# A change to a kernel

A Trainium2 kernel in raw Bass. Each change is traced through the code before it is run; then its result is given, and at the end why.

## The inputs

From the reference program:

~~~python
D_MODEL = 1024
BATCH = 1
SEQ = 256
DEPTH = 2
N_META = 16
CHUNK = 128
PAD = CHUNK - N_META
EPS = 1e-6
NEG_INF = -1e30
D_FF = 2816
FOX_HEADS = 8
FOX_DIM = 64
FOX_W = FOX_HEADS * FOX_DIM
GDN_HEADS = 4
GDN_DK = 128
GDN_DV = 128
GDN_CONV = 4
GDN_QKW = GDN_HEADS * GDN_DK
GDN_VW = GDN_HEADS * GDN_DV
GDN_QKV = 2 * GDN_QKW + GDN_VW
HYB_SIZES = (FOX_W, FOX_W, FOX_W, FOX_HEADS, GDN_QKV, GDN_HEADS, GDN_HEADS, GDN_VW)
HYB_IN = 3 * FOX_W + FOX_HEADS + GDN_QKV + 2 * GDN_HEADS + GDN_VW
MIX_W = FOX_W + GDN_VW
RWKV_HEAD = 64
RWKV_HEADS = D_MODEL // RWKV_HEAD
RWKV_DECAY_LORA = 64
RWKV_A_LORA = 64
RWKV_GATE_LORA = 160
RWKV_GN_EPS = 64e-5
_first_inputs = first_inputs
_narrow_inputs = first_inputs
ATTN_HEADS = 8
HEAD_DIM = 64
ATTN_W = ATTN_HEADS * 2 * HEAD_DIM
Q_BLOCK = 128
LRU_W = D_MODEL
LRU_BLOCKS = 8
LRU_BW = LRU_W // LRU_BLOCKS
LRU_C = 8.0
CONV_W = 4
N_BRANCH = 2
IN_COLS = 3 * ATTN_W + 2 * LRU_W + N_BRANCH * D_MODEL
PEER_HEADS = 8
N_KEYS = 128
def setup_inputs(seed=0):
    out = dict(first_inputs(seed))
    for name, value in second_inputs(seed + 1).items():
        if name != "x":
            out[name + "_2"] = value
    return out
def setup_inputs(seed=0):
    import zlib
    import numpy as np
    out = dict(_drawn_inputs(seed))
    spreads = {}
    factors = {'lambda_qk_2': 3.553,
     'subln_g_2': 29.877,
     'conv_b_2': 6.587,
     'gate_a_b_2': 23.674,
     'gate_x_b_2': 22.879}
    for name, (base, spread) in spreads.items():
        noise = np.random.default_rng([zlib.crc32(name.encode()), seed]).standard_normal(out[name].shape)
        drawn = base * np.exp(spread * noise) if base else spread * noise
        out[name] = __import__('jax').numpy.asarray(drawn.astype(out[name].dtype))
    for name, factor in factors.items():
        out[name] = (out[name] * factor).astype(out[name].dtype)
    return out
~~~

## The kernel

This version passes the check below. Parts that the changes do not touch are left out, as marked.

~~~python
import itertools
import math
from collections import namedtuple
from contextlib import ExitStack, contextmanager
import numpy as np
import concourse.bass as bass
from concourse import mybir
F32 = mybir.dt.float32
U32 = mybir.dt.uint32
ALU = mybir.AluOpType
ACT = mybir.ActivationFunctionType
AX = mybir.AxisListType.X
P = 128
D = 1024
KD = D // P
# ... lines 16 to 37 left out
EXTRA = 2 * REGION
# ... lines 39 to 59 left out
def constant(cst, name, rows=slice(None), first=0, n=None):
# ... lines 61 to 89 left out
    for name, first, heads, wide, value in (("sel", ROW_F, FOX_H, P, -8.0), ("sel_g64", ROW_A, GDN_H, C, 1.0),
                                            ("sel", ROW_A, GDN_H, P, 1.0), ("sel", ROW_B, GDN_H, P, 1.0),
                                            ("spread_one", 0, KD, P, 1.0), ("spread_two", 0, 2 * KD, P // 2, 1.0)):
# ... lines 93 to 114 left out
        self.n, self.shared = 0, ()
# ... lines 116 to 118 left out
def phase(nc, *names, shared=()):
    names = ("act_step", "dve_step", "pool_step") + names
    first = SEMS[TURN.n % 2]
    used = range(first, first + len(names))
    assert len(names) <= SEMS[1] - SEMS[0]
    if set(shared) & set(TURN.shared):
        nc.all_engine_barrier()
    with ExitStack() as ctx:
        sems = {n: ctx.enter_context(nc.semaphore(n, num=k)) for n, k in zip(names, used)}
        with nc.Block() as block:
            yield block, named(**sems)
        nc.sync.sem_clear(used)
        for s in shared:
            nc.sync.sem_clear(s)
        TURN.n, TURN.shared = TURN.n + 1, tuple(shared)
class Weights:
    def __init__(self, nc, ctx):
        self.ring = ctx.enter_context(nc.sbuf_tensor("weight_ring", [P, RING], F32))
        self.landed = [[ctx.enter_context(nc.semaphore(f"weights_landed_{r}{s}")) for s in range(2)] for r in range(2)]
    def slot(self, region, s, wide):
        at = region * REGION + s * SLOT
        return self.ring[:, at:at + wide]
# ... lines 141 to 143 left out
    def rest(self, eng, region, tile, wide, count, tile_ready, per):
        with eng.Fori(1, count // 2) as i:
            for s in range(2):
                eng.wait_ge(tile_ready, (2 * i + s - 1) * per)
                eng.dma_start(self.slot(region, s, wide), tile(2 * i + s)).then_inc(self.landed[region][s], 16)
def vec(ctx_vec, name, first=0, n=None):
# ... lines 150 to 166 left out
    act.activation(rs, bank, ACT.Sqrt, bias=EPS, scale=1.0 / D).then_inc(S.root, 1)
# ... lines 168 to 170 left out
def head_sums(pe, cst, src, tiles, heads_per_tile, out, done):
    rows = KD * heads_per_tile
    for m in range(tiles):
        pick = constant(cst, ("pick_one", "pick_two")[heads_per_tile - 1], first=rows - heads_per_tile * (m + 1), n=rows)
        mm = pe.matmul(out[0:rows, :], pick, src[:, m, :], start=(m == 0), stop=(m == tiles - 1))
    mm.then_inc(done, 1)
# ... lines 177 to 182 left out
def gemm_pe(pe, w, region, count, halves, rhs, banks, ready, free, ktiles=KD, hidden=None, early=None):
# ... lines 184 to 201 left out
def first_block(nc, a, w, x, xn, norm, late_const, cst, vcs, psum, psum_all):
# ... lines 203 to 207 left out
    W2 = 2 * KD * P
# ... lines 209 to 217 left out
    def load_rest(sp, g, count, tile_ready, per, cleared=None):
# ... lines 219 to 228 left out
    PRODUCTS = 7
# ... lines 230 to 232 left out
        lo, hi = slice(0, hw), slice(hw, wide)
# ... lines 234 to 293 left out
                    def product(out, left, right, js, first, end, onto=False):
                        for j in js:
                            mm = pe.matmul(out, left(j), right(j), start=first and j == js[0], stop=end and j == js[-1], skip_group_check=onto)
                        mm.then_inc(S.products, 1)
# ... lines 298 to 645 left out
    def solve_dve(dve, S, step, c, groups, b, banks_of, beside=None):
# ... lines 647 to 680 left out
    def hybrid(g):
        banks = [b[:, 0:T] for b in psum]
        NZ = 24
        GATES_LATE = 4
        PADC = CONV - 1
        with ExitStack() as cx:
# ... lines 687 to 707 left out
                    def _(sp):
                        load_rest(sp, g, NZ // 2, S.tile_ready, 2)
                        for landed in w.landed[g % 2]:
                            sp.wait_ge(landed, 16 * (NZ // 4))
# ... lines 712 to 780 left out
            with ExitStack() as c2:
# ... lines 782 to 788 left out
                with ExitStack() as c3:
                    sb3 = lambda n, shape: c3.enter_context(nc.sbuf_tensor(n, shape, F32))
# ... lines 791 to 897 left out
                            def take_out(u):
                                hp, n = units[u]
                                t0, tn = TOK_TILES[n]
                                dve.wait_ge(S.fox_out, u + 1)
                                dve.tensor_copy(mixed[:, hp, t0:t0 + tn], fox_bank[:, 0:tn]).then_inc(S.fox_read, 1)
# ... lines 903 to 993 left out
                            def exps(u):
                                hp, n = units[u]
                                t0, tn = TOK_TILES[n]
                                act.wait_ge(S.shifted, u + 1)
                                for j in range(2):
                                    s = s_sb[0:tn, u % 3, j, 0:t0 + tn]
                                    last = act.activation(s, s, ACT.Exp, bias=st[0:tn, u % 2, 3, j:j + 1], scale=FOX_D ** -0.5)
                                last.then_inc(S.exps, 1)
# ... lines 1002 to 1071 left out
                        def _(sp):
                            load_rest(sp, g + 1, KD // 2, S.tile_ready, 2)
# ... lines 1074 to 1143 left out
                            def take_out(c):
                                act.wait_ge(S.o_product, c + 1)
                                act.activation(ot[:, pair(c), :], psum[c % 2][:, 0:2 * P].rearrange("p (g n) -> p g n", g=2), ACT.Copy).then_inc(S.o_read, 1)
# ... lines 1147 to 1255 left out
    def rwkv(g, kept, lora):
        banks = [b[:, 0:T] for b in psum]
        MU_R, MU_W, MU_K, MU_V, MU_A, MU_G = range(6)
        FALL = math.exp(-0.5)
        with ExitStack() as cx:
            sb = lambda n, shape, where=cx: where.enter_context(nc.sbuf_tensor(n, shape, F32))
# ... lines 1262 to 1277 left out
                    def _(sp):
                        load_rest(sp, g, KD // 2, S.k_ready, 2)
                        load_rest(sp, g + 1, KD // 2, S.v_ready, 2)
                        load_rest(sp, g + 2, KD // 2, S.r_ready, 2, cleared=(g + 1) % 2)
# ... lines 1282 to 1480 left out
            with ExitStack() as c3:
                yt = v
                with ExitStack() as c4:
# ... lines 1484 to 1490 left out
                    NT, X = (sb(f"rw_{name}", [P, n], c4) for name in ("NT", "X"))
                    NL = sb("rw_NL", [P, LEVELS - 1, n], c4)
                    XT = sb("rw_XT", [P, 2, n], c4)
# ... lines 1494 to 1601 left out
                            def take_out(c):
                                n = min(C, T - c * C)
                                act.wait_ge(S.y_out, c + 1)
                                act.activation(yt[:, :, c * C:c * C + n], bank7[:, :, 0:n], ACT.Copy).then_inc(S.y_read, 1)
# ... lines 1606 to 1735 left out
                with phase(nc, *NEXT_NORM, "sums", "centred", "y_squares", "variances", "y_root", "y_inverse", "y_spread", "y_ready", "tile_ready", "bank_free",
                           shared=w.landed[(g + 3) % 2]) as (block, S):
                    @block.sync
                    def _(sp):
                        load_rest(sp, g + 3, KD // 2, S.tile_ready, 2)
# ... lines 1741 to 1754 left out
                    def _(act):
                        for m in range(KD):
                            act.wait_ge(S.centred, m + 1)
                            act.activation(sq[:, m, :], yt[:, m, tail], ACT.Square).then_inc(S.y_squares, 1)
                        act.wait_ge(S.variances, 1)
                        act.activation(inverse, tail_banks[0][0:RWKV_H, :], ACT.Sqrt, bias=GN_EPS, scale=1.0 / RWKV_N).then_inc(S.y_root, 1)
                        squares_act(act, S, S.bank_free, 4, tail)
# ... lines 1762 to 1798 left out
T2 = SEQ
QT = T2 // P
AH, AD = 8, 64
LRU_C = 8.0
LN_EPS, RMS_EPS = 1e-5, 1e-6
ALPHA = (2.0 * DEPTH) ** 0.25
PH, NKEYS, TOPK = 8, 128, 16
# ... lines 1806 to 1815 left out
def constants2():
# ... lines 1817 to 1820 left out
    bias = np.where(rel[:, None, :] >= 0, -8.0 * slopes[None, :, None] * rel[:, None, :], 8 * NEG)
# ... lines 1822 to 1827 left out
def second_block(nc, a, w, h, scaled, spare, cst, psum, psum_all):
    with ExitStack() as ctx:
        vcs = ctx.enter_context(nc.sbuf_tensor("vec2_sb", [P, NV2], F32))
        cst2 = ctx.enter_context(nc.sbuf_tensor("const2_sb", [P, NCONST2], F32))
        small = ctx.enter_context(nc.sbuf_tensor("small2", [P, 8, KD], F32))
        lam = ctx.enter_context(nc.sbuf_tensor("lam", [P, 8], F32))
        rs2 = ctx.enter_context(nc.sbuf_tensor("rs2", [P, T2], F32))
# ... lines 1835 to 1842 left out
        arena = ctx.enter_context(nc.sbuf_tensor("expert_rows", [P, TOPK * 2 * D], F32))
        rows = arena[:, :].rearrange("p (j d) -> p j d", j=TOPK)
        def area(first, *shape):
            part = arena[:, first:first + math.prod(shape)]
            if len(shape) == 2:
                return part.rearrange("p (a b) -> p a b", a=shape[0])
            return part.rearrange("p (a b c) -> p a b c", a=shape[0], b=shape[1])
        banks = [b[:, 0:T2] for b in psum]
        W2 = 2 * KD * P
        def const(name):
            return constant(cst, name)
        def vec2(name, first=0, n=None):
# ... lines 1855 to 1857 left out
        alibi = cst2[:, CONST2["alibi"][0]:CONST2["alibi"][0] + AH * T2].rearrange("p (h k) -> p h k", h=AH)
        alpha = cst2[:, CONST2["alpha"][0]:CONST2["alpha"][0] + P]
        iota = cst2[:, CONST2["iota"][0]:CONST2["iota"][0] + TOPK]
        for l in range(DEPTH):
            tile = {n: (lambda i, n=n: a[n][l, i]) for n in ("w_in2", "br_attn", "br_lru", "w_out2", "peer_q")}
            with ExitStack() as mixer:
                NZ = 48
                NQK = 16
                late_tile = lambda i: a["w_in2"][l, NQK // 2 + i]
                PADC = 3
                z = area(0, NZ, PADC + T2)
                cuts = list(itertools.accumulate((NZ * (PADC + T2), QT * D, AH * T2)))
                v, oa, free = area(cuts[0], QT, D), area(cuts[1], AH, T2), cuts[2]
# ... lines 1871 to 1873 left out
                gr, gates = z[:, 24:32, PADC:], z[:, 32:48, PADC:]
                branch_at = (None, cuts[0], 16 * (PADC + T2), 0)
                branch_slot = lambda p: arena[:, branch_at[p]:branch_at[p] + W2] if p else w.ring[:, EXTRA:EXTRA + W2]
                with ExitStack():
                    wv = area(free, KD, D)
                    QK, KP, HALF, PRODUCTS = NQK // 2, KD // 2, T2 // 2, 7
                    lo, hi = slice(0, HALF), slice(HALF, T2)
                    beside = free + KD * D
                    wsum = arena[:, beside:beside + 2 * 4 * KP * P].rearrange("p (b s j m) -> p b s j m", b=2, s=4, j=KP)
                    beside += 2 * 4 * KP * P
                    tin = arena[:, beside:beside + 4 * KP * HALF].rearrange("p (s j t) -> p s j t", s=4, j=KP)
                    beside += 4 * KP * HALF
# ... lines 1886 to 1891 stand in the diff
                    quad = lambda p: [psum[4 * (p % 2) + i][:, 0:HALF] for i in range(4)]
                    with phase(nc, "extra", "products", "weight_sums", "input_sums", "copied", "second", "third", "fourth", "taken", "scaled_out", "vectors", "v_weights", "v_ready", "soft_exp", "soft_log", "lam_sums", "lam_exp",
                               "constants", "root", "h_ready", shared=w.landed[0]) as (block, S):
                        @block.sync
                        def _(sp):
                            sp.dma_start(vcs[:, :], a["vec2"][l]).then_inc(S.vectors, 16)
                            for p in range(2, QK):
                                if p >= 3:
                                    sp.wait_ge(S.products, PRODUCTS * (p - 2))
                                sp.dma_start(p_slot(p), tile["w_in2"](p)).then_inc(p_landed(S, p), 16)
                            w.first(sp, 1, late_tile, W2)
                        @block.scalar
                        def _(act):
                            if l == 0:
                                act.activation(rs2[:, :], psum[7][:, 0:T2], ACT.Sqrt, bias=EPS, scale=1.0 / D).then_inc(S.root, 1)
                            act.wait_ge(S.vectors, 16)
                            for p in range(QK):
                                act.wait_ge(S.products, PRODUCTS * p + 1)
# ... lines 1910 to 1928 left out
                        def _(pe):
                            def product(out, left, right, onto=False):
                                for j in range(KP):
                                    mm = pe.matmul(out, left(j), right(j), start=j == 0 and not onto, stop=j == KP - 1, skip_group_check=onto)
                                mm.then_inc(S.products, 1)
                            for p in range(QK):
                                bank, wt, ws = quad(p), raw(p), wsum[:, p % 2]
# ... lines 1936 to 1973 left out
                        def _(dve):
                            step = Steps(dve, S.dve_step)
                            def weight_sum(p, n):
                                wt, ws = raw(p), wsum[:, p % 2]
                                if n == 0:
                                    dve.wait_ge(p_landed(S, p), 16 * (p // 3 + 1))
                                    if p >= 2:
                                        dve.wait_ge(S.products, PRODUCTS * (p - 1))
                                if n in (1, 3):
                                    dve.wait_ge(S.weight_sums, 4 * p + 1 + n // 2)
# ... lines 1984 to 1994 stand in the diff
                                dve.wait_ge(S.copied, 2 * p + 1)
                                dve.tensor_tensor(part[:, U2, p % 2, :], part[:, P1, p % 2, :], quad(p)[2], ALU.add).then_inc(S.second, 1)
                            def third_part(p):
                                dve.wait_ge(S.products, PRODUCTS * p + 4)
                                dve.wait_ge(S.second, p + 1)
                                dve.tensor_tensor(part[:, U3, p % 2, :], part[:, U2, p % 2, :], quad(p)[3], ALU.add).then_inc(S.third, 1)
                            def take(p):
                                z1, z2 = z[:, 2 * p, PADC:], z[:, 2 * p + 1, PADC:]
                                dve.wait_ge(S.products, PRODUCTS * p + 5)
                                dve.tensor_copy(z1[:, lo], quad(p)[0]).then_inc(S.taken, 1)
                                dve.wait_ge(S.products, PRODUCTS * p + 6)
                                dve.tensor_tensor(z1[:, hi], part[:, U2, p % 2, :], quad(p)[1], ALU.add).then_inc(S.taken, 1)
                                dve.wait_ge(S.copied, 2 * p + 2)
                                dve.wait_ge(S.third, p + 1)
                                dve.tensor_tensor(z2[:, hi], part[:, U3, p % 2, :], part[:, P5, p % 2, :], ALU.add).then_inc(S.fourth, 1)
                                dve.wait_ge(S.products, PRODUCTS * p + 7)
                                dve.tensor_tensor(z2[:, lo], part[:, U2, p % 2, :], quad(p)[3], ALU.add).then_inc(S.taken, 1)
# ... lines 2012 to 2025 left out
                            for p in range(QK):
# ... lines 2027 to 2033 left out
                                if p:
                                    third_part(p)
                                if p + 1 < QK:
                                    weight_sum(p + 1, 3)
                                take(p)
                                if l == 0:
                                    scale_pair(p)
                                    if 2 <= p < 6:
                                        for m in (2 * p - 4, 2 * p - 3):
# ... lines 2043 to 2048 stand in the diff
                            step(dve.tensor_scalar(one, u, 0.0, None, ALU.is_equal))
                            step(dve.tensor_tensor(u, u, one, ALU.add))
                            step(dve.reciprocal(u, u))
                            step(dve.tensor_tensor(u, u, e, ALU.mult))
                            step(dve.tensor_tensor(u, u, ln, ALU.mult))
                            step(dve.tensor_tensor(one, one, e, ALU.mult))
                            step(dve.tensor_tensor(u, u, one, ALU.add))
                            step(dve.tensor_scalar(q, vec2("lambda"), -1.0, 0.0, ALU.mult, ALU.max))
                            step(dve.tensor_tensor(u, u, q, ALU.add))
# ... lines 2058 to 2060 left out
                            for n in range(2):
                                last = dve.tensor_tensor_reduce(lq[:, 2 * n, :], lq[:, 2 * n, :], lq[:, 2 * n + 1, :], 1.0, 0.0, ALU.mult, ALU.add, lam[:, n:n + 1])
                            last.then_inc(S.lam_sums, 1)
                            dve.wait_ge(S.lam_exp, 1)
                            step(dve.tensor_tensor(lam[:, 4:5], lam[:, 3:4], lam[:, 2:3], ALU.subtract))
                            step(dve.tensor_tensor(lam[:, 5:6], lam[:, 4:5], vec2("lam_init"), ALU.subtract))
                            for n in range(QT):
                                for half in range(2):
                                    dve.wait_ge(S.v_ready, 2 * n + half + 1)
                                    last = dve.tensor_copy(v[:, n, half * 512:(half + 1) * 512], psum[4 + 2 * n + half][:, :])
                            step(last)
                units = [(hp, n) for n in range(QT) for hp in range(AH // 2)]
                with ExitStack() as c1:
# ... lines 2074 to 2124 stand in the diff
                                for j in range(2):
# ... lines 2126 to 2136 stand in the diff
                                for j in range(2):
                                    hd = 2 * hp + j
# ... lines 2139 to 2222 stand in the diff
                    QUARTERS = [slice(k, k + 2) for k in range(0, KD, 2)]
                    with phase(nc, "o_spread", "o_scaled", "gate_sums", "gate_in", "gate_tanh", "decays", "mult_ready", "roots", "gelu",
                               "branch_gates", "branch_ready", "branch_read", shared=w.landed[0]) as (block, S):
                        branch_banks = banks[4:8]
                        @block.sync
                        def _(sp):
                            for p in range(3):
                                sp.dma_start(branch_slot(p), tile["br_lru"](p)).then_inc(branch_in[p], 16)
                            w.rest(sp, 0, tile["br_attn"], W2, KD // 2, S.branch_ready, 2)
                        @block.vector
                        def _(dve):
                            step = Steps(dve, S.dve_step)
                            def gate_branch(tiles):
                                for m in tiles:
                                    dve.wait_ge(S.branch_ready, m + 1)
                                    dve.tensor_tensor(z[:, 32 + m, PADC:], branch_banks[m % 4], z[:, 32 + m, PADC:], ALU.mult).then_inc(S.branch_read, 1)
# ... lines 2239 to 2300 left out
                        def _(act):
                            for n in range(2 * KD):
                                k, which = n // 2, n % 2
                                act.wait_ge(S.gate_sums, n + 1)
                                act.activation((mult, ig)[which][:, k, :], banks[n % 4], ACT.Sigmoid,
                                               bias=vec2(("gate_a_b", "gate_x_b")[which], k, 1)).then_inc(S.gate_in, 1)
# ... lines 2307 to 2319 left out
            with ExitStack() as experts:
                sb = lambda n, shape, dt=F32: experts.enter_context(nc.sbuf_tensor(f"{n}_{l}", shape, dt))
# ... lines 2322 to 2333 left out
                probs = sb("best_exp", [P, QT, TOPK])
# ... lines 2335 to 2350 left out
                with phase(nc, *names, "held", "dve_held", "found", "slot_free", "dotted", "gelus", "weights_ready", "diagonals", "shifted", "exps",
# ... lines 2352 to 2358 left out
                    landed = S[first:first + TOPK]
# ... lines 2360 to 2606 left out
                        def exps(u, n):
                            act.wait_ge(S.shifted, u + 1)
                            act.activation(probs[:, n, :], probs[:, n, :], ACT.Exp).then_inc(S.exps, 1)
# ... lines 2610 to 2837 left out
def tiles_of(wt, halves=1):
# ... lines 2839 to 2845 left out
    for c, (first, n) in enumerate(((0, 4), (4, 4), (8, 3))):
# ... lines 2847 to 2857 left out
    bias, alog = np.zeros((P, 1), hyb.dtype), np.zeros((P, 1), hyb.dtype)
# ... lines 2859 to 2913 left out
def program(nc, a, out):
    with ExitStack() as ctx:
        x = ctx.enter_context(nc.sbuf_tensor("x", [P, KD, T], F32))
        xn = ctx.enter_context(nc.sbuf_tensor("xn", [P, KD, T], F32))
        kept = ctx.enter_context(nc.sbuf_tensor("cst", [P, NKEPT], F32))
        w = Weights(nc, ctx)
        TURN.n, TURN.shared = 0, ()
        psum_all = ctx.enter_context(nc.psum_tensor("psum_all", [P, 8 * 512], F32))
        psum = [psum_all[:, n * 512:(n + 1) * 512] for n in range(8)]
        late_const = ctx.enter_context(nc.semaphore("late_const"))
        with ExitStack() as first:
            sb = lambda n, shape: first.enter_context(nc.sbuf_tensor(n, shape, F32))
# ... lines 2926 to 2931 left out
                def _(sp):
                    for half in range(2):
                        ks = slice(half * KD // 2, (half + 1) * KD // 2)
                        sp.dma_start(x[:, ks, :], a["x0"][:, ks, :]).then_inc(S.x_in, 16)
                    sp.dma_start(kept[:, 0:2 * P], a["const"][:, 0:2 * P]).then_inc(S.ones_in, 16)
                    w.first(sp, 0, lambda i: a["ffn_in"][0, i], 2 * KD * P)
                    sp.dma_start(kept[:, 2 * P:NKEPT], a["const"][:, 2 * P:NKEPT]).then_inc(late_const, 16)
                    sp.dma_start(early[:, :], a["const"][:, NKEPT:NCONST]).then_inc(late_const, 16)
                    sp.wait_ge(S.ones_in, 16)
                @block.scalar
                def _(act):
                    act.dma_start(vcs, a["vec"]).then_inc(S.vec_in, 16)
                    act.wait_ge(S.vec_in, 16)
                @block.vector
                def _(dve):
                    gain = vec(vcs, "ffn_norm", 0, KD)
                    dve.wait_ge(S.vec_in, 16)
                    dve.wait_ge(S.x_in, 16 * 2)
                    for m in range(KD):
                        dve.tensor_scalar(xn[:, m, :], x[:, m, :], gain[:, m:m + 1], None, ALU.mult).then_inc(S.scaled, 1)
                    dve.wait_ge(S.scaled, KD)
# ... lines 2953 to 2958 left out
            def _(sp):
                sp.dma_start(out, h).then_inc(S.stored, 16)
                sp.wait_ge(S.stored, 16)
# ... lines 2962 to 2976 left out
~~~

## The check

Each version is built for the chip and then run in the instruction-level simulator with its race detector on. The run must end, and the outputs must be finite and agree with the reference within bounds. A version can fail by a data race, a semaphore race, a deadlock, NaN or inf, wrong values, a read of memory that it has not written, or a refusal by the build. The simulator fills memory that was never written with NaN and refuses most reads of bytes that still belong to an earlier tile.

## Change 1, to the kernel above

~~~diff
--- before.py
+++ after.py
@@ -1886,6 +1886,7 @@
                     part = arena[:, beside:beside + 4 * 2 * HALF].rearrange("p (q b t) -> p q b t", q=4, b=2)
                     P1, P5, U2, U3 = range(4)
                     x_in = (h if l else scaled).rearrange("p (j e) t -> p j e t", e=2)
+                    x_late = h.rearrange("p (j e) t -> p j e t", e=2)
                     p_slot = lambda p: w.ring[:, EXTRA:EXTRA + W2] if p % 3 == 2 else w.slot(0, p % 3, W2)
                     raw = lambda p: p_slot(p).rearrange("p (h j e m) -> p h j e m", h=2, j=KP, e=2)
                     p_landed = lambda S, p: S.extra if p % 3 == 2 else w.landed[0][p % 3]
@@ -1984,11 +1985,13 @@
                                 one, two = ((wt[:, 1, :, 0, :], wt[:, 1, :, 1, :]), (ws[:, 0], wt[:, 0, :, 0, :]),
                                             (wt[:, 0, :, 0, :], wt[:, 1, :, 0, :]), (wt[:, 0, :, 1, :], ws[:, 1]))[n]
                                 dve.tensor_tensor(ws[:, n], one, two, ALU.subtract if n else ALU.add).then_inc(S.weight_sums, 1)
+                            def input_pair(x_, n):
+                                return ((x_[:, :, 0, hi], x_[:, :, 0, lo]), (x_[:, :, 1, hi], tin[:, 0]),
+                                        (x_[:, :, 1, hi], x_[:, :, 0, hi]), (x_[:, :, 1, lo], tin[:, 1]))[n]
                             def input_sum(n):
                                 if n in (1, 3):
                                     dve.wait_ge(S.input_sums, 1 + n // 2)
-                                one, two = ((x_in[:, :, 0, hi], x_in[:, :, 0, lo]), (x_in[:, :, 1, hi], tin[:, 0]),
-                                            (x_in[:, :, 1, hi], x_in[:, :, 0, hi]), (x_in[:, :, 1, lo], tin[:, 1]))[n]
+                                one, two = input_pair(x_in, n)
                                 dve.tensor_tensor(tin[:, n], one, two, ALU.subtract).then_inc(S.input_sums, 1)
                             def second_part(p):
                                 dve.wait_ge(S.products, PRODUCTS * p + 3)
@@ -2043,6 +2046,9 @@
                                             dve.tensor_tensor(h[:, m, :], scaled[:, m, :], rs2[:, :], ALU.mult).then_inc(S.h_ready, 1)
                             if l == 0:
                                 dve.wait_ge(S.scaled_out, QK)
+                                dve.wait_ge(S.h_ready, KD)
+                                for n in range(4):
+                                    step(dve.tensor_tensor(tin[:, n], *input_pair(x_late, n), ALU.subtract))
                             dve.wait_ge(S.soft_log, 1)
                             e, ln, u, one, q = (small[:, n, :] for n in range(5))
                             step(dve.tensor_scalar(u, e, 1.0, -1.0, ALU.add, ALU.add))
@@ -2074,51 +2080,93 @@
                     work = free + KD * T2
                     s_sb = area(work, 2, 4, T2)
                     pt = area(work + 8 * T2, 2, QT, P)
-                    st = area(work + 8 * T2 + 2 * QT * P, 4, 4)
-                    sc = lambda u: psum_all[:, (u % 2) * 1024:(u % 2 + 1) * 1024].rearrange("p (c k) -> p c k", c=4)
+                    st = area(work + 8 * T2 + 2 * QT * P, 2, 4, 4)
+                    sc = psum_all[:, 0:1024].rearrange("p (c k) -> p c k", c=4)
                     turn = lambda j, m: psum[4][:, (2 * j + m) * P:(2 * j + m + 1) * P]
-                    per_unit = (NZ - NQK) // 2 // len(units)
-                    late_bank = lambda t: psum[6 + t % 2]
-                    with phase(nc, "late_ready", "late_read", "scores", "added", "shifted", "exps", "probs", "turned", "turned_in", "attn_out", "attn_read", "o_squares", "o_sums",
-                               "o_root", "conv_step", shared=w.landed[1]) as (block, S):
+                    LATE = (NZ - NQK) // 2
+                    late_slot = lambda t: w.ring[:, EXTRA:EXTRA + W2] if t % 3 == 2 else w.slot(1, t % 3, W2)
+                    late_raw = lambda t: late_slot(t).rearrange("p (h j e m) -> p h j e m", h=2, j=KP, e=2)
+                    late_landed = lambda S, t: (S.extra if t % 3 == 2 else w.landed[1][t % 3], 16 * (t // 3 + 1))
+                    late_quad = [psum[b][:, 0:HALF] for b in (6, 7, 2, 3)]
+                    late_out = lambda t: (z[:, NQK + 2 * t, PADC:], z[:, NQK + 2 * t + 1, PADC:])
+                    with phase(nc, "extra", "products", "weight_sums", "copied", "second", "third", "fourth", "taken", "low_taken", "scores", "added", "shifted", "exps", "probs",
+                               "turned", "turned_in", "attn_out", "attn_read", "o_squares", "o_sums", "o_root", "conv_step", shared=w.landed[1]) as (block, S):
                         @block.sync
                         def _(sp):
-                            w.rest(sp, 1, late_tile, W2, (NZ - NQK) // 2, S.late_ready, 1)
+                            for t in range(2, LATE):
+                                if t >= 3:
+                                    sp.wait_ge(S.products, PRODUCTS * (t - 2))
+                                sp.dma_start(late_slot(t), late_tile(t)).then_inc(late_landed(S, t)[0], 16)
                             sp.dma_start(wg[:, :, :, :], a["lru_w"][l]).then_inc(lru_in, 16)
                             w.first(sp, 0, tile["br_attn"], W2)
+                        @block.gpsimd
+                        def _(pool):
+                            for t in range(LATE):
+                                wt, ws = late_raw(t), wsum[:, t % 2]
+                                pool.wait_ge(*late_landed(S, t))
+                                if t >= 2:
+                                    pool.wait_ge(S.products, PRODUCTS * (t - 1))
+                                pool.tensor_tensor(ws[:, 0], wt[:, 1, :, 0, :], wt[:, 1, :, 1, :], ALU.add).then_inc(S.weight_sums, 1)
+                                pool.wait_ge(S.weight_sums, 4 * t + 1)
+                                pool.tensor_tensor(ws[:, 1], ws[:, 0], wt[:, 0, :, 0, :], ALU.subtract).then_inc(S.weight_sums, 1)
+                                pool.tensor_tensor(ws[:, 2], wt[:, 0, :, 0, :], wt[:, 1, :, 0, :], ALU.subtract).then_inc(S.weight_sums, 1)
+                                pool.wait_ge(S.weight_sums, 4 * t + 2)
+                                pool.tensor_tensor(ws[:, 3], wt[:, 0, :, 1, :], ws[:, 1], ALU.subtract).then_inc(S.weight_sums, 1)
+                            pool.wait_ge(S.weight_sums, 4 * LATE)
                         @block.tensor
                         def _(pe):
-                            def late_part(t, half, ks):
-                                wt = w.slot(1, t % 2, W2).rearrange("p (h k m) -> p h k m", h=2, k=KD)
-                                for k in ks:
-                                    mm = pe.matmul(late_bank(t)[:, half * T2:(half + 1) * T2], wt[:, half, k, :], h[:, k, :],
-                                                   start=(k == 0), stop=(k == KD - 1))
-                                return mm
+                            def product(out, left, right, onto=False):
+                                for j in range(KP):
+                                    mm = pe.matmul(out, left(j), right(j), start=j == 0 and not onto, stop=j == KP - 1, skip_group_check=onto)
+                                mm.then_inc(S.products, 1)
                             def late_begin(t):
-                                pe.wait_ge(w.landed[1][t % 2], 16 * (t // 2 + 1))
-                                if t >= 2:
-                                    pe.wait_ge(S.late_read, t - 1)
-                            def late_product(t):
-                                late_begin(t)
-                                late_part(t, 0, range(KD))
-                                late_part(t, 1, range(KD)).then_inc(S.late_ready, 1)
+                                bank, wt, ws = late_quad, late_raw(t), wsum[:, t % 2]
+                                pe.wait_ge(*late_landed(S, t))
+                                if t:
+                                    pe.wait_ge(S.low_taken, t)
+                                product(bank[0], lambda j: wt[:, 0, j, 0, :], lambda j: x_late[:, j, 0, lo])
+                                pe.wait_ge(S.weight_sums, 4 * t + 1)
+                                if t:
+                                    pe.wait_ge(S.taken, 2 * t - 1)
+                                product(bank[1], lambda j: ws[:, 0, j, :], lambda j: tin[:, 0, j, :])
+                                pe.wait_ge(S.weight_sums, 4 * t + 2)
+                                if t:
+                                    pe.wait_ge(S.second, t)
+                                product(bank[2], lambda j: ws[:, 1, j, :], lambda j: tin[:, 1, j, :])
+                                pe.wait_ge(S.weight_sums, 4 * t + 3)
+                                if t:
+                                    pe.wait_ge(S.taken, 2 * t)
+                                product(bank[3], lambda j: ws[:, 2, j, :], lambda j: tin[:, 2, j, :])
+                            def late_onto(t):
+                                bank, wt, ws = late_quad, late_raw(t), wsum[:, t % 2]
+                                pe.wait_ge(S.copied, 2 * t + 1)
+                                product(bank[0], lambda j: wt[:, 0, j, 1, :], lambda j: x_late[:, j, 1, lo], onto=True)
+                                pe.wait_ge(S.copied, 2 * t + 2)
+                                pe.wait_ge(S.weight_sums, 4 * t + 4)
+                                product(bank[1], lambda j: ws[:, 3, j, :], lambda j: x_late[:, j, 1, hi], onto=True)
+                            def late_end(t):
+                                bank, wt = late_quad, late_raw(t)
+                                pe.wait_ge(S.third, t + 1)
+                                product(bank[3], lambda j: wt[:, 1, j, 1, :], lambda j: tin[:, 3, j, :], onto=True)
                             def score(u):
                                 hp, n = units[u]
                                 kn = (n + 1) * P
-                                if u >= 2:
-                                    pe.wait_ge(S.added, u - 1)
+                                if u:
+                                    pe.wait_ge(S.added, u)
                                 for half in range(2):
                                     q = slice(64 * half, 64 * half + 64)
                                     for j in range(2):
                                         hd = 2 * hp + j
-                                        o = sc(u)[:, 2 * half + j, 0:kn]
+                                        o = sc[:, 2 * half + j, 0:kn]
                                         mm = pe.matmul(o, z[q, hd, PADC + n * P:PADC + (n + 1) * P], z[q, 8 + hd, PADC:PADC + kn], start=True, stop=True)
                                 mm.then_inc(S.scores, 1)
                             score(0)
                             for u, (hp, n) in enumerate(units):
                                 if u + 1 < len(units):
                                     score(u + 1)
-                                late_product(per_unit * u)
+                                late_begin(2 * u)
+                                late_onto(2 * u)
+                                late_end(2 * u)
                                 pe.wait_ge(S.probs, u + 1)
                                 if u:
                                     pe.wait_ge(S.turned_in, u)
@@ -2126,11 +2174,10 @@
                                     for m in range(n + 1):
                                         mm = pe.transpose(turn(j, m), s_sb[:, u % 2, j, m * P:(m + 1) * P], ident)
                                 mm.then_inc(S.turned, 1)
+                                late_begin(2 * u + 1)
                                 if u + 1 < len(units):
-                                    late_product(per_unit * u + 1)
-                                else:
-                                    late_begin(per_unit * u + 1)
-                                    late_part(per_unit * u + 1, 0, range(0, 4))
+                                    late_onto(2 * u + 1)
+                                    late_end(2 * u + 1)
                                 pe.wait_ge(S.turned_in, u + 1)
                                 if u:
                                     pe.wait_ge(S.attn_read, u)
@@ -2139,84 +2186,136 @@
                                     for m in range(n + 1):
                                         mm = pe.matmul(psum[5][:, j * P:(j + 1) * P], v[:, m, hd * P:(hd + 1) * P], pt[:, j, m, :], start=(m == 0), stop=(m == n))
                                 mm.then_inc(S.attn_out, 1)
-                            last_late = per_unit * len(units) - 1
-                            late_part(last_late, 0, range(4, KD))
-                            pe.wait_ge(S.late_read, last_late)
+                            late_onto(LATE - 1)
+                            pe.wait_ge(S.turned_in, len(units))
                             pe.wait_ge(S.o_squares, len(units))
-                            head_sums(pe, cst, z[:, 0:AH, PADC:], AH, 1, banks[6], S.o_sums)
-                            late_part(last_late, 1, range(KD)).then_inc(S.late_ready, 1)
+                            head_sums(pe, cst, z[:, 0:AH, PADC:], AH, 1, banks[4], S.o_sums)
+                            late_end(LATE - 1)
                         @block.vector
                         def _(dve):
                             step = Steps(dve, S.dve_step)
                             conv_step = Steps(dve, S.conv_step)
                             taps = vec2("conv_w").rearrange("p (j k) -> p j k", j=4)
                             def conv(k):
-                                dve.wait_ge(S.late_read, k // 2 + 1)
+                                dve.wait_ge(S.low_taken, k // 2 + 1)
+                                dve.wait_ge(S.fourth, k // 2 + 1)
+                                dve.wait_ge(S.taken, 2 * (k // 2 + 1))
                                 conv_step(dve.tensor_scalar(xc[:, k, :], z[:, 16 + k, 0:T2], taps[:, 0, k:k + 1], vec2("conv_b", k, 1), ALU.mult, ALU.add))
                                 for j in range(1, 4):
                                     conv_step(dve.scalar_tensor_tensor(out=xc[:, k, :], in0=z[:, 16 + k, j:j + T2], scalar=taps[:, j, k:k + 1], in1=xc[:, k, :],
                                                                        op0=ALU.mult, op1=ALU.add))
-                            for u, (hp, n) in enumerate(units):
+                            def late_parts(t):
+                                bank, b = late_quad, t % 2
+                                dve.wait_ge(S.products, PRODUCTS * t + 3)
+                                dve.wait_ge(S.copied, 2 * t + 1)
+                                dve.tensor_tensor(part[:, U2, b, :], part[:, P1, b, :], bank[2], ALU.add).then_inc(S.second, 1)
+                                dve.wait_ge(S.products, PRODUCTS * t + 4)
+                                dve.wait_ge(S.second, t + 1)
+                                dve.tensor_tensor(part[:, U3, b, :], part[:, U2, b, :], bank[3], ALU.add).then_inc(S.third, 1)
+                            def late_take(t):
+                                bank, b = late_quad, t % 2
+                                z1, z2 = late_out(t)
+                                dve.wait_ge(S.products, PRODUCTS * t + 6)
+                                dve.tensor_tensor(z1[:, hi], part[:, U2, b, :], bank[1], ALU.add).then_inc(S.taken, 1)
+                                dve.wait_ge(S.third, t + 1)
+                                dve.wait_ge(S.copied, 2 * t + 2)
+                                dve.tensor_tensor(z2[:, hi], part[:, U3, b, :], part[:, P5, b, :], ALU.add).then_inc(S.fourth, 1)
+                                dve.wait_ge(S.products, PRODUCTS * t + 7)
+                                dve.tensor_tensor(z2[:, lo], part[:, U2, b, :], bank[3], ALU.add).then_inc(S.taken, 1)
+                            def add(u):
+                                hp, n = units[u]
                                 kn = (n + 1) * P
                                 s = s_sb[:, u % 2, :, 0:kn]
                                 dve.wait_ge(S.scores, u + 1)
                                 if u >= 2:
                                     dve.wait_ge(S.turned, u - 1)
                                 for c in range(4):
-                                    last = dve.tensor_tensor_reduce(s[:, c, :], sc(u)[:, c, 0:kn], alibi[:, 2 * hp + c % 2, T2 - kn:], 1.0, -3e38, ALU.add, ALU.max, st[:, 0, c:c + 1])
+                                    last = dve.tensor_tensor_reduce(s[:, c, :], sc[:, c, 0:kn], alibi[:, 2 * hp + c % 2, T2 - kn:], 1.0, -3e38, ALU.add, ALU.max, st[:, u % 2, 0, c:c + 1])
                                 last.then_inc(S.added, 1)
                                 dve.wait_ge(S.added, u + 1)
-                                dve.tensor_scalar(st[:, 3, :], st[:, 0, :], -AD ** -0.5, None, ALU.mult).then_inc(S.shifted, 1)
+                                dve.tensor_scalar(st[:, u % 2, 3, :], st[:, u % 2, 0, :], -AD ** -0.5, None, ALU.mult).then_inc(S.shifted, 1)
+                            def weigh(u):
+                                n = units[u][1]
+                                s, t = s_sb[:, u % 2, :, 0:(n + 1) * P], st[:, u % 2]
                                 dve.wait_ge(S.exps, u + 1)
-                                step(dve.tensor_reduce(st[:, 1, :], s, AX, ALU.add))
-                                step(dve.reciprocal(st[:, 2, :], st[:, 1, :]))
-                                step(dve.tensor_scalar(st[:, 2, 2:4], st[:, 2, 2:4], lam[:, 5:6], None, ALU.mult))
+                                step(dve.tensor_reduce(t[:, 1, :], s, AX, ALU.add))
+                                step(dve.reciprocal(t[:, 2, :], t[:, 1, :]))
+                                step(dve.tensor_scalar(t[:, 2, 2:4], t[:, 2, 2:4], lam[:, 5:6], None, ALU.mult))
                                 for j in range(2):
-                                    last = dve.tensor_scalar(s[:, 2 + j, :], s[:, 2 + j, :], st[:, 2, 2 + j:3 + j], None, ALU.mult)
+                                    last = dve.tensor_scalar(s[:, 2 + j, :], s[:, 2 + j, :], t[:, 2, 2 + j:3 + j], None, ALU.mult)
                                 step(last)
                                 for j in range(2):
-                                    last = dve.scalar_tensor_tensor(out=s[:, j, :], in0=s[:, j, :], scalar=st[:, 2, j:j + 1], in1=s[:, 2 + j, :],
+                                    last = dve.scalar_tensor_tensor(out=s[:, j, :], in0=s[:, j, :], scalar=t[:, 2, j:j + 1], in1=s[:, 2 + j, :],
                                                                     op0=ALU.mult, op1=ALU.add)
                                 last.then_inc(S.probs, 1)
+                            def take_out(u):
+                                hp, n = units[u]
+                                dve.wait_ge(S.attn_out, u + 1)
+                                dve.tensor_copy(oa[:, 2 * hp:2 * hp + 2, n * P:(n + 1) * P], psum[5][:, 0:2 * P].rearrange("p (j t) -> p j t", j=2)).then_inc(S.attn_read, 1)
+                            add(0)
+                            for u in range(len(units)):
+                                if u:
+                                    late_take(2 * u - 1)
+                                    take_out(u - 1)
+                                weigh(u)
+                                late_parts(2 * u)
+                                if u + 1 < len(units):
+                                    add(u + 1)
+                                late_take(2 * u)
                                 if 2 <= u < 6:
                                     conv(2 * u - 4)
                                     conv(2 * u - 3)
-                                dve.wait_ge(S.attn_out, u + 1)
-                                dve.tensor_copy(oa[:, 2 * hp:2 * hp + 2, n * P:(n + 1) * P], psum[5][:, 0:2 * P].rearrange("p (j t) -> p j t", j=2)).then_inc(S.attn_read, 1)
+                                late_parts(2 * u + 1)
+                            take_out(len(units) - 1)
+                            late_take(LATE - 1)
                             step(dve.tensor_tensor(lam[:, 6:7], vec2("subln_g"), vec2("one_minus"), ALU.mult))
                             dve.wait_ge(S.o_root, 1)
                             step(dve.reciprocal(rs2[0:AH, :], rs2[0:AH, :]))
                         @block.scalar
                         def _(act):
-                            def take_late(t):
-                                act.wait_ge(S.late_ready, t + 1)
-                                act.activation(z[:, NQK + 2 * t:NQK + 2 * t + 2, PADC:], late_bank(t).rearrange("p (h t) -> p h t", h=2), ACT.Copy).then_inc(S.late_read, 1)
+                            def copy_parts(t):
+                                act.wait_ge(S.products, PRODUCTS * t + 1)
+                                if t >= 2:
+                                    act.wait_ge(S.second, t - 1)
+                                act.activation(part[:, P1, t % 2, :], late_quad[0], ACT.Copy).then_inc(S.copied, 1)
+                                act.wait_ge(S.products, PRODUCTS * t + 2)
+                                if t >= 2:
+                                    act.wait_ge(S.fourth, t - 1)
+                                act.activation(part[:, P5, t % 2, :], late_quad[1], ACT.Copy).then_inc(S.copied, 1)
+                            def take_low(t):
+                                act.wait_ge(S.products, PRODUCTS * t + 5)
+                                act.activation(late_out(t)[0][:, lo], late_quad[0], ACT.Copy).then_inc(S.low_taken, 1)
+                            def exps(u):
+                                act.wait_ge(S.shifted, u + 1)
+                                for c in range(4):
+                                    s = s_sb[:, u % 2, c, 0:(units[u][1] + 1) * P]
+                                    last = act.activation(s, s, ACT.Exp, bias=st[:, u % 2, 3, c:c + 1], scale=AD ** -0.5)
+                                last.then_inc(S.exps, 1)
                             def head_squares(u):
                                 hp, n = units[u]
                                 act.wait_ge(S.attn_read, u + 1)
                                 act.activation(z[:, 2 * hp:2 * hp + 2, PADC + n * P:PADC + (n + 1) * P], oa[:, 2 * hp:2 * hp + 2, n * P:(n + 1) * P],
                                                ACT.Square).then_inc(S.o_squares, 1)
+                            exps(0)
                             for u, (hp, n) in enumerate(units):
-                                kn = (n + 1) * P
-                                act.wait_ge(S.shifted, u + 1)
-                                for c in range(4):
-                                    s = s_sb[:, u % 2, c, 0:kn]
-                                    last = act.activation(s, s, ACT.Exp, bias=st[:, 3, c:c + 1], scale=AD ** -0.5)
-                                last.then_inc(S.exps, 1)
+                                copy_parts(2 * u)
                                 if u:
                                     head_squares(u - 1)
-                                take_late(per_unit * u)
+                                take_low(2 * u)
+                                if u + 1 < len(units):
+                                    exps(u + 1)
                                 act.wait_ge(S.turned, u + 1)
                                 if u:
                                     act.wait_ge(S.attn_out, u)
                                 act.activation(pt[:, :, 0:n + 1, :], psum[4][:, :].rearrange("p (j m t) -> p j m t", j=2, m=2)[:, :, 0:n + 1, :],
                                                ACT.Copy).then_inc(S.turned_in, 1)
+                                copy_parts(2 * u + 1)
                                 if u + 1 < len(units):
-                                    take_late(per_unit * u + 1)
+                                    take_low(2 * u + 1)
                             head_squares(len(units) - 1)
+                            take_low(LATE - 1)
                             act.wait_ge(S.o_sums, 1)
-                            act.activation(rs2[0:AH, :], banks[6][0:AH, :], ACT.Sqrt, bias=RMS_EPS, scale=1.0 / P).then_inc(S.o_root, 1)
-                            take_late(per_unit * len(units) - 1)
+                            act.activation(rs2[0:AH, :], banks[4][0:AH, :], ACT.Sqrt, bias=RMS_EPS, scale=1.0 / P).then_inc(S.o_root, 1)
                 with ExitStack() as c2:
                     ig = z[:, 0:KD, PADC:]
                     th = z[:, KD:2 * KD, PADC:]
~~~

### Trace

1. The diff, hunk by hunk.
- `x_late`: `h` viewed as even/odd k-tiles.
- `input_pair` is factored out of `input_sum`.
- For l == 0, `tin[:, 0..3]` is rebuilt from `h` after `S.h_ready >= KD`.
- Attention phase: `st` doubles; `sc` shrinks to banks 0-1; the late tiles (LATE = 16) become seven products in banks 6, 7, 2, 3 with three weight slots; 22 semaphore names.
- GpSimd writes `wsum`.
- PE, DVE and ACT loops are rewritten around `part`, `tin`, `wsum`; `head_sums` moves to bank 4.

2. Arena layout. `free` = 48·259 + 2048 + 2048 = 16528. `wv` ends at 24720, `wsum` (4096) at 28816, `tin` (2048) at 30864, `part` (1024) at 31888, of 32768. In the attention phase `work` = 18576, `s_sb` ends at 20624, `pt` at 21136, `st` (32) at 21168. Nothing reaches 24720. Any other area of `c1` is defined in left-out lines. `area(first, 2, 4, 4)` takes the three-dim branch.

3. Semaphore count. `phase` adds three names. The attention phase goes from 15 + 3 = 18 to 22 + 3 = 25, against `assert len(names) <= SEMS[1] - SEMS[0]`. `SEMS` is left out. The first phase has 20 + 3 = 23. The expert phase declares TOPK = 16 `landed` semaphores and ten more printed names, 29 with the three steps, if `landed` lies among its names as `S[first:first + TOPK]` suggests. That would cover 25.

4. Rebuild of `tin`. Is PE still reading `tin`? `take(7)` waits `S.products >= 56` earlier in the DVE stream, which covers all products. `h` is written for p = 2..5, m = 0..7, eight increments, matching KD. `step` is defined in left-out lines; its use between dependent operations elsewhere marks it as increment and wait, which orders n = 1 behind n = 0. For l = 1, `x_in` is `h` already.

5. Weight slots. `w.first` loads t = 0, 1. Slot t % 3 with wait 16·(t//3+1): t = 3 waits `landed[1][0] >= 32`, t = 5 waits `extra >= 32`, t = 15 waits `landed[1][0] >= 96` after loads 0, 3, 6, 9, 12, 15. The DMA for t waits `products >= 7(t-2)`, all products of t-3. GpSimd's reads of tile t-3 are covered through PE: product 6 waits `weight_sums >= 4t+4`. One DMA is in flight per semaphore.

6. GpSimd. Operands are SBUF only, as GpSimd needs. The overwrite of `ws` waits `products >= 7(t-1)`, the end of tile t-2. Can `weight_sums >= 4t+2` be met by `ws[:, 2]` instead of `ws[:, 1]`? The Trainium skill, GPSIMD Engine Reference, says each core works its own 16 partitions in turn and an instruction completes when all eight cores are done. Each core finishes `ws[:, 1]` first, so count 4t+2 implies it. The final wait is 64 = 4·16.

7. Product numbering. Order per tile: 1 bank[0], 2 bank[1], 3 bank[2], 4 bank[3], 5 onto bank[0], 6 onto bank[1], 7 onto bank[3]. Readers wait +1 (P1), +2 (P5), +3, +4, +5 (`take_low`), +6, +7, matching `take(p)`. Overwrites: bank[0] waits `low_taken >= t`, bank[1] `taken >= 2t-1`, bank[2] `second >= t`, bank[3] `taken >= 2t`. Onto writes wait `copied` 2t+1, 2t+2 and `third >= t+1`. Each quadrant has its own bank, so no `start` clears another group's bits.

8. Reuse of `part`. ACT rewrites P1 after `second >= t-1` and P5 after `fourth >= t-1`, both tile t-2. DVE rewrites U2 for tile t after `products >= 7t+3`; PE passed `taken >= 2t-1` before product 2, which is past the increment 2t-2 of tile t-2's last U2 read. The `third` read of t-2 is covered by `late_end(t-2)`. U3 is rewritten after product 4, behind `taken >= 2t`, and `fourth` of t-2 is reached via ACT's P5 wait and `copied >= 2t` at `late_onto(t-1)` only for t-3; for t-2 it precedes the `taken` increments in DVE's queue, which the Trainium skill, PSUM — Partial Sum Buffer, states is strict FIFO. In `late_take`, U2 was awaited by `second >= t+1`.

9. Deadlock, unit 0. PE: score(0); score(1) needs `added` 1 from add(0). late_begin(0) needs GpSimd only. late_onto(0) needs `copied`: ACT runs exps(0), then copy_parts(0). late_end(0) needs `third` 1: DVE runs weigh(0), then late_parts(0). `probs` 1 is already given, so the transposes run. late_begin(1) needs `low_taken` 1 and `taken` 1, 2: DVE does add(1) (scores 2 present), then late_take(0). late_onto(1) needs copy_parts(1): ACT passes exps(1), `turned` 1, the `pt` copy. late_parts(1) gives `third` 2, and `attn_out` 1 follows.

10. Deadlock, unit 1 to the end. score(2) needs `added` 2, given. late_begin(2) needs take_low(1) and late_take(1), whose products 12 to 14 are issued. add(2) waits `turned >= 1`, given. ACT's head_squares(0) follows take_out(0). At u = 2, conv(0) waits tile 0 counts; conv(7) at u = 5 waits tile 3. At u = 7, PE runs late_begin(15), the attention matmuls, late_onto(15); DVE does late_parts(15), take_out(7); ACT does head_squares(7), take_low(15); PE does `head_sums`, late_end(15); late_take(15) gets 112 = 7·16. No cycle appears.

11. Scores, `st` and `s_sb`. score(u) waits `added >= u`, attached to the last reduce of add(u-1). add(u+1) writes `st[:, (u+1)%2, 3]` after weigh(u) waited `exps >= u+1`, so exps(u-1) is done. It writes `s_sb` after `turned >= u`. Row 0 of that slot was read by the `shifted` instruction of u-1, covered by the same `exps` chain.

12. Bank 4 and `z`. `head_sums` waits `turned_in >= 8`, so ACT's reads of bank 4 are over; its first matmul has `start`. head_squares(u-1) writes q columns read by score(u-1), ordered through `attn_read`; score(u+1) uses another head pair or token block. `psum[5]` keeps `attn_read >= u`. The removed `late_read` waits are replaced in `conv` by three waits covering all four quarters. DVE's later `step` on `lam` and its wait for `S.o_root` follow the phase's last writes to `z`, unlike the removed final `take_late`; the block exit is in unseen code.

13. Values. `weight_sum`'s four pairs equal GpSimd's, and the combinations equal `take(p)`. With a = wt[0,e0], b = wt[0,e1], z1 lo = a·x0lo + b·x1lo, as required. The first phase's product lines are left out.

14. Forecast. No fault certain on every schedule was found. Possible ones, in order: the semaphore assert of step 3, then the race detector's view of the same-engine pairs in steps 6 and 8. The riskiest new access is product 7 onto bank[3] against DVE's read, closed by `pe.wait_ge(S.third, t + 1)`. The version should pass.

Verdict before the run: it passes the check (chance of passing: 70 in 100).

### Result

The version passed the check. It also gave the right result on a Trainium2 chip.

## Why change 1 passed

A near version failed with a data race:

~~~text
PsumBankConflict: PSUM bank conflict (core 0): Activation READ(psum_all) and the earlier PE WRITE(psum_all) both use PSUM bank 6, partitions 0-31, and nothing orders them: the earlier instruction is PE instruction #7382 and engine Activation is only synchronized with PE instructions through #7378.
Prior Instruction I-17590 :  PE Matmult out=[dt.float32@psum_all_set+3200:[[4096, 128], [1, 128]]] in=[dt.float32@expert_rows_set+29200:[[32768, 128], [1, 128]], dt.float32@expert_rows_set+25104:[[32768, 128], [1, 128]]] start_tensor_calc=False stop_tensor_calc=True tile_size=(128, 128) tile_position=(0, 0)  update:S[products]++1
[cut]
~~~

From that version to this one (the hunks that bear on the fault; 6 others are left out):

~~~diff
--- before.py
+++ after.py
@@ -2082,5 +2082,5 @@
                     pt = area(work + 8 * T2, 2, QT, P)
                     st = area(work + 8 * T2 + 2 * QT * P, 2, 4, 4)
-                    sc = lambda u: psum_all[:, (u % 2) * 1024:(u % 2 + 1) * 1024].rearrange("p (c k) -> p c k", c=4)
+                    sc = psum_all[:, 0:1024].rearrange("p (c k) -> p c k", c=4)
                     turn = lambda j, m: psum[4][:, (2 * j + m) * P:(2 * j + m + 1) * P]
                     LATE = (NZ - NQK) // 2
@@ -2088,5 +2088,5 @@
                     late_raw = lambda t: late_slot(t).rearrange("p (h j e m) -> p h j e m", h=2, j=KP, e=2)
                     late_landed = lambda S, t: (S.extra if t % 3 == 2 else w.landed[1][t % 3], 16 * (t // 3 + 1))
-                    late_quad = lambda t: [psum[6 + t % 2][:, i * HALF:(i + 1) * HALF] for i in range(4)]
+                    late_quad = [psum[b][:, 0:HALF] for b in (6, 7, 2, 3)]
                     late_out = lambda t: (z[:, NQK + 2 * t, PADC:], z[:, NQK + 2 * t + 1, PADC:])
                     with phase(nc, "extra", "products", "weight_sums", "copied", "second", "third", "fourth", "taken", "low_taken", "scores", "added", "shifted", "exps", "probs",
@@ -2116,42 +2116,47 @@
                         @block.tensor
                         def _(pe):
-                            def product(out, left, right, first=False):
+                            def product(out, left, right, onto=False):
                                 for j in range(KP):
-                                    mm = pe.matmul(out, left(j), right(j), start=first and j == 0, stop=j == KP - 1, skip_group_check=True)
+                                    mm = pe.matmul(out, left(j), right(j), start=j == 0 and not onto, stop=j == KP - 1, skip_group_check=onto)
                                 mm.then_inc(S.products, 1)
                             def late_begin(t):
-                                bank, wt, ws = late_quad(t), late_raw(t), wsum[:, t % 2]
+                                bank, wt, ws = late_quad, late_raw(t), wsum[:, t % 2]
                                 pe.wait_ge(*late_landed(S, t))
-                                if t >= 2:
-                                    pe.wait_ge(S.taken, 2 * (t - 1))
-                                    pe.wait_ge(S.low_taken, t - 1)
-                                product(bank[0], lambda j: wt[:, 0, j, 0, :], lambda j: x_late[:, j, 0, lo], first=True)
+                                if t:
+                                    pe.wait_ge(S.low_taken, t)
+                                product(bank[0], lambda j: wt[:, 0, j, 0, :], lambda j: x_late[:, j, 0, lo])
                                 pe.wait_ge(S.weight_sums, 4 * t + 1)
+                                if t:
+                                    pe.wait_ge(S.taken, 2 * t - 1)
                                 product(bank[1], lambda j: ws[:, 0, j, :], lambda j: tin[:, 0, j, :])
                                 pe.wait_ge(S.weight_sums, 4 * t + 2)
+                                if t:
+                                    pe.wait_ge(S.second, t)
                                 product(bank[2], lambda j: ws[:, 1, j, :], lambda j: tin[:, 1, j, :])
                                 pe.wait_ge(S.weight_sums, 4 * t + 3)
+                                if t:
+                                    pe.wait_ge(S.taken, 2 * t)
                                 product(bank[3], lambda j: ws[:, 2, j, :], lambda j: tin[:, 2, j, :])
                             def late_onto(t):
-                                bank, wt, ws = late_quad(t), late_raw(t), wsum[:, t % 2]
+                                bank, wt, ws = late_quad, late_raw(t), wsum[:, t % 2]
                                 pe.wait_ge(S.copied, 2 * t + 1)
-                                product(bank[0], lambda j: wt[:, 0, j, 1, :], lambda j: x_late[:, j, 1, lo])
+                                product(bank[0], lambda j: wt[:, 0, j, 1, :], lambda j: x_late[:, j, 1, lo], onto=True)
                                 pe.wait_ge(S.copied, 2 * t + 2)
                                 pe.wait_ge(S.weight_sums, 4 * t + 4)
-                                product(bank[1], lambda j: ws[:, 3, j, :], lambda j: x_late[:, j, 1, hi])
+                                product(bank[1], lambda j: ws[:, 3, j, :], lambda j: x_late[:, j, 1, hi], onto=True)
                             def late_end(t):
-                                bank, wt = late_quad(t), late_raw(t)
+                                bank, wt = late_quad, late_raw(t)
                                 pe.wait_ge(S.third, t + 1)
-                                product(bank[3], lambda j: wt[:, 1, j, 1, :], lambda j: tin[:, 3, j, :])
+                                product(bank[3], lambda j: wt[:, 1, j, 1, :], lambda j: tin[:, 3, j, :], onto=True)
                             def score(u):
                                 hp, n = units[u]
                                 kn = (n + 1) * P
-                                if u >= 2:
-                                    pe.wait_ge(S.added, u - 1)
+                                if u:
+                                    pe.wait_ge(S.added, u)
                                 for half in range(2):
                                     q = slice(64 * half, 64 * half + 64)
                                     for j in range(2):
                                         hd = 2 * hp + j
-                                        o = sc(u)[:, 2 * half + j, 0:kn]
+                                        o = sc[:, 2 * half + j, 0:kn]
                                         mm = pe.matmul(o, z[q, hd, PADC + n * P:PADC + (n + 1) * P], z[q, 8 + hd, PADC:PADC + kn], start=True, stop=True)
                                 mm.then_inc(S.scores, 1)
@@ -2274,12 +2278,12 @@
                                 if t >= 2:
                                     act.wait_ge(S.second, t - 1)
-                                act.activation(part[:, P1, t % 2, :], late_quad(t)[0], ACT.Copy).then_inc(S.copied, 1)
+                                act.activation(part[:, P1, t % 2, :], late_quad[0], ACT.Copy).then_inc(S.copied, 1)
                                 act.wait_ge(S.products, PRODUCTS * t + 2)
                                 if t >= 2:
                                     act.wait_ge(S.fourth, t - 1)
-                                act.activation(part[:, P5, t % 2, :], late_quad(t)[1], ACT.Copy).then_inc(S.copied, 1)
+                                act.activation(part[:, P5, t % 2, :], late_quad[1], ACT.Copy).then_inc(S.copied, 1)
                             def take_low(t):
                                 act.wait_ge(S.products, PRODUCTS * t + 5)
-                                act.activation(late_out(t)[0][:, lo], late_quad(t)[0], ACT.Copy).then_inc(S.low_taken, 1)
+                                act.activation(late_out(t)[0][:, lo], late_quad[0], ACT.Copy).then_inc(S.low_taken, 1)
                             def exps(u):
                                 act.wait_ge(S.shifted, u + 1)
~~~

The delicate place is `copy_parts`: ACT reads `late_quad[0]` after only `S.products >= PRODUCTS * t + 1`, while PE goes straight on to product 2. The rule, from the Trainium skill, PSUM — Partial Sum Buffer, is that two engines in one bank and 32-partition quadrant collide even on disjoint columns; the message applies the same rule. The line `late_quad = [psum[b][:, 0:HALF] for b in (6, 7, 2, 3)]` keeps it right: each part has its own bank, and banks 2 and 3 are free because `sc` shrank to `psum_all[:, 0:1024]`. PE re-enters bank 6 only behind `S.copied >= 2 * t + 1` and `S.low_taken >= t`.

The near version cut one bank, `psum[6 + t % 2]`, into four column ranges. In its message I-17590 writes at 3200 = 6·512 + 128, range 1 of bank 6. Its inputs, 29200 = 28816 + 384 and 25104 = 24720 + 384, are `tin[:, 0, 3, :]` and `ws[:, 0, 3, :]`: the last matmul of product 2, #7382. ACT is synchronized only through #7378, four matmuls earlier, the end of product 1. The message does not print the read, but among ACT's printed reads of the late bank only the P1 copy waits for product 1 alone; the P5 copy and `take_low` wait for products 2 and 5, which cover #7382. The P1 copy's wait stands unchanged in the passing version and it still reads bank 6; what differs is that product 2 now writes bank 7. The near version on a chip: not run.

The trace in hindsight. Step 7 decided it, on half the ground: it saw that each part has its own bank and listed the waits, but concluded only about `start` bits and never asked whether ACT reads a bank while PE writes it, the near version's fault. Step 14 ranked another access riskiest. One false phrase: step 9, "late_begin(0) needs GpSimd only"; it also waits `late_landed(S, 0)`, `w.landed[1][0] >= 16`. The message's offsets confirm step 2's 24720 and 28816. Steps 3, 4 and 13 rested on left-out lines (`SEMS`, `Steps`, the first phase's products); step 8 rested on DVE queue order. The result settles that 25 semaphores fit and that the detector accepts the pairs of steps 6 and 8.

To carry over. When matmul products are read from PSUM one by one while PE continues, find the bank of each read and check that PE's next writes go to another bank or 32-partition quadrant, wait on that read, or are themselves waited for by it; disjoint columns of one bank and quadrant do not separate two engines.
